# A change to a kernel

A Trainium2 kernel in raw Bass. Each change is traced through the code before it is run; then its result is given, and at the end why.

## The inputs

From the reference program:

~~~python
D_MODEL = 2048
BATCH = 1
SEQ = 256
DEPTH = 1
DEC_BATCH = 8
DEC_SEQ = 8
PAST_LEN = 2048
PAGE_SIZE = 128
ATT_HEADS = 8
HEAD_DIM = 128
D_ATT = ATT_HEADS * HEAD_DIM
D_CONV = D_MODEL - D_ATT
CONV_WIDTH = 3
DIL_PAIRS = ((128, 1), (512, 4), (2048, 16))
ATT_WINDOW = max(w for w, _ in DIL_PAIRS)
BAND_BLOCK = 128
ROPE_THETA = 10000.0
PEER_HEADS = 8
N_SUBKEYS = 128
N_EXPERTS = N_SUBKEYS * N_SUBKEYS
PEER_KEY_DIM = 256
PEER_TOPK = 16
PEER_TOKEN_BLOCK = 128
PLE_DIM = 256
DEEPNORM_ALPHA = (2.0 * DEPTH) ** 0.25
DEEPNORM_BETA = (8.0 * DEPTH) ** -0.25
LN_EPS = 1e-5
kernel_name = "hymba_dilated_conv_peer_decoder_step"
_drawn_inputs = setup_inputs
def setup_inputs(seed: int = 0) -> dict:
    key = jax.random.key(seed)
    ks = jax.random.split(key, 24)
    nrm = lambda k, shape, s: jax.random.normal(k, shape, jnp.float32) * s
    n_buf = min(ATT_WINDOW, PAST_LEN)
    d_in = 3 * D_ATT + 3 * D_CONV
    return {
        "x_prompt": nrm(ks[0], (BATCH, SEQ, D_MODEL), 1.0),
        "x_sample": nrm(ks[1], (DEC_BATCH, DEC_SEQ, D_MODEL), 1.0),
        "state_attn_k": nrm(ks[2], (DEPTH, DEC_BATCH, n_buf, ATT_HEADS, HEAD_DIM), 1.0),
        "state_attn_v": nrm(ks[3], (DEPTH, DEC_BATCH, n_buf, ATT_HEADS, HEAD_DIM), 1.0),
        "state_conv": nrm(ks[4], (DEPTH, DEC_BATCH, CONV_WIDTH - 1, D_CONV), 1.0),
        "p_prompt": nrm(ks[5], (DEPTH, BATCH, SEQ, PLE_DIM), 1.0),
        "p_sample": nrm(ks[6], (DEPTH, DEC_BATCH, DEC_SEQ, PLE_DIM), 1.0),
        "w_in": nrm(ks[7], (DEPTH, D_MODEL, d_in), D_MODEL ** -0.5),
        "w_conv": nrm(ks[8], (DEPTH, CONV_WIDTH, D_CONV), CONV_WIDTH ** -0.5),
        "w_out": nrm(ks[9], (DEPTH, D_MODEL, D_MODEL), D_MODEL ** -0.5 * DEEPNORM_BETA),
        "ln1_g": 1.0 + nrm(ks[10], (DEPTH, D_MODEL), 0.01),
        "ln1_b": nrm(ks[11], (DEPTH, D_MODEL), 0.01),
        "peer_wq": nrm(ks[12], (DEPTH, D_MODEL, PEER_HEADS * PEER_KEY_DIM), D_MODEL ** -0.5),
        "peer_subkeys": nrm(ks[13], (DEPTH, 2, N_SUBKEYS, PEER_KEY_DIM // 2), (PEER_KEY_DIM // 2) ** -0.5),
        "peer_u": nrm(ks[14], (DEPTH, N_EXPERTS, D_MODEL), D_MODEL ** -0.5),
        "peer_v": nrm(ks[15], (DEPTH, N_EXPERTS, D_MODEL), DEEPNORM_BETA),
        "ln2_g": 1.0 + nrm(ks[16], (DEPTH, D_MODEL), 0.01),
        "ln2_b": nrm(ks[17], (DEPTH, D_MODEL), 0.01),
        "ple_gate": nrm(ks[18], (DEPTH, D_MODEL, D_MODEL), D_MODEL ** -0.5),
        "ple_proj": nrm(ks[19], (DEPTH, PLE_DIM, D_MODEL), PLE_DIM ** -0.5),
    }
def setup_inputs(seed=0):
    import zlib
    import numpy as np
    out = dict(_drawn_inputs(seed))
    spreads = {}
    factors = {}
    for name, (base, spread) in spreads.items():
        noise = np.random.default_rng([zlib.crc32(name.encode()), seed]).standard_normal(out[name].shape)
        drawn = base * np.exp(spread * noise) if base else spread * noise
        out[name] = __import__('jax').numpy.asarray(drawn.astype(out[name].dtype))
    for name, factor in factors.items():
        out[name] = (out[name] * factor).astype(out[name].dtype)
    return out
~~~

## The kernel

This version passes the check below. Parts that the changes do not touch are left out, as marked.

~~~python
import concourse.bass as bass
from concourse import mybir
from contextlib import ExitStack
D = 2048
HEADS, DH = 8, 128
DA = HEADS * DH
DC = D - DA
TP, NB, NS = 256, 8, 8
TS = NB * NS
N = TS + TP
PAST = 2048
KT = D // 128
# ... lines 13 to 15 left out
TILES = [(0, TS), (TS, 128), (TS + 128, 128)]
# ... lines 17 to 19 left out
CW = 512
KP = 4
PPC = KT // KP
GA, RA = 96, 8
OLD = 16 * GA
GB, RB = 128, 4
OLD_COLS, LAST_COLS = GA * RA, GB * RB
OLD_T, LAST_T = OLD_COLS // 128, LAST_COLS // 128
# ... lines 28 to 34 stand in the diff
IN_CHUNKS = (0, 1, 2, 3, 4, 5, 6, 7, 10, 11, 8, 9)
NSLOT = 7
DSLOT = 3
PAIRS = PH * TOPK
PE_ROWS = tuple(7 * i + 1 for i in range(18))
VEC_ROWS = [(1, j) for j in range(PAIRS) if j not in PE_ROWS] + [(2, j) for j in range(PAIRS)]
R1, NPE = PAIRS - len(PE_ROWS), len(PE_ROWS)
HALF = D // 2
EG = 4
GROUPS = 2 * 128 // EG
PIECES = 2 * NK
# ... lines 46 to 51 stand in the diff
SCORES = [(t, g, 4 * (g % 2) + t - 1) for g in range(4) for t in (1, 2)] + [(0, g, g) for g in range(2)]
T_ROUNDS = [(T_ALL, 8), (T_MID, 4), (T_LAST, 4)]
def decoder_step(nc, x_p, x_s, st_k, st_v, k_parts, v_parts, st_c, p_p, p_s, w_in, w_conv, w_out, ln1_g, ln1_b,
# ... lines 55 to 64 left out
    KB = 1024
# ... lines 66 to 71 left out
    oks = o_ks.rearrange("a b n h d -> (a b) n (h d)")
# ... lines 73 to 83 left out
    def at(name, shape, dt, off):
        used.append(name)
        return nc.alloc_sbuf_tensor_at(name, shape, dt, offset=BASE + off)
    raw = at("w_raw", [128, 2, KP, CW], f32, 0)
    whi = at("w_hi", [128, 2, KP, CW], f32r, 16 * KB)
    wlo = at("w_lo", [128, 2, KP, CW], f32r, 32 * KB)
    zrows = at("conv_rows_out", [2 + 2 * NB, DC], f32, 72 * KB + 8 * ZW * 4)
    sc0 = at("decode_peer_scores", [128, NF // 2, NK], f32, 40 * KB)
    cand0 = at("decode_candidates", [128, PH, TOPK, TOPK], f32, 64 * KB)
    hot0 = at("decode_one_hot", [128, PH, TOPK, TOPK], f32, 72 * KB)
# ... lines 94 to 100 stand in the diff
    gm = at("gate_matrix", [128, 2 * 128, NK], f32, 0)
    plew = at("ple_weights", [128, 2, D], f32, 0)
    ples = at("ple_out_early", [128, 3, D], f32, 16 * KB)
    pleo = at("ple_out", [128, 3, D], f32, 16 * KB)
    graw = at("gate_w_raw", [128, 2, KP, CW], f32, 40 * KB)
    ghi = at("gate_w_hi", [128, 2, KP, CW], f32r, 56 * KB)
    ln2 = at("ln2_gain_bias", [128, 2, D], f32, 160 * KB)
    thi2 = at("out_T_hi", [128, KT, TP], f32r, 88 * KB)
    tlo2 = at("out_T_lo", [128, KT, TP], f32r, 104 * KB)
    dec2 = at("out_decode_T", [128, KT, 2 * TS], f32r, 120 * KB)
# ... lines 111 to 114 left out
    qkv_s = at("qkv_decode", [TS, 3 * DA], f32, 96 * KB)
    qs = at("q_T_decode", [128, HEADS, TS], f32, 108 * KB)
    ks = at("k_T_decode", [128, HEADS, TS], f32, 110 * KB)
    qp = at("q_T_prompt", [128, HEADS, TP], f32, 112 * KB)
    kp = at("k_T_prompt", [128, HEADS, TP], f32, 120 * KB)
    xt = at("x_tokens", [128, 3, D], f32, 128 * KB)
    rtmp = at("rope_products", [128, 4, DA], f32, 128 * KB)
    psm = at("prompt_scores", [128, 2, 3, 128], f32, 144 * KB)
    ppt = at("prompt_probs_T", [128, 2, 3, 128], f32, 147 * KB)
    att = at("attention_T", [128, HEADS, N], f32, 128 * KB)
    ssm = at("decode_scores", [128, SCOLS], f32, 138 * KB)
# ... lines 126 to 131 stand in the diff
    ring = [at(f"expert_rows{i}", [128, D], f32, (152 if i < DSLOT else 96 - 24) * KB + i * 8 * KB) for i in range(NSLOT)]
    xd2 = at("decode_out_tokens", [128, D], f32, 152 * KB)
    xt2 = at("prompt_out_tokens", [128, 2, D], f32, 0)
    prow = [at(f"transposed_expert_rows{i}", [128, D], f32, a * KB) for i, a in enumerate((72, 184))]
    rowT = at("expert_rows_T", [128, KT, 128], f32, 176 * KB)
    tokT = at("prompt_tokens_T", [128, KT, 128], f32, 64 * KB)
# ... lines 138 to 185 left out
    ident = small("identity", [128, 128], f32, 4)
# ... lines 187 to 189 left out
    nmx = small("neg_row_max", [128, 2, 2], f32, 4)
# ... lines 191 to 197 left out
    cosb = small("rope_cos", [128, 3, DH // 2], f32, 4)
    sinb = small("rope_sin", [128, 3, DH // 2], f32, 4)
# ... lines 200 to 214 left out
    hdot = small("dots", [128, 3, 128], f32, 4)
    eT = small("expert_parts_T", [128, 2, 2, 128], f32, 4)
    aT = small("expert_weights_T", [128, 128], f32, 4)
# ... lines 218 to 224 stand in the diff
        sem = lambda name: ctx.enter_context(nc.semaphore(name))
        xd_in = sem("x_decode_in")
        x_in, c_in, c2_in = sem("x_in"), sem("consts_in"), sem("late_consts_in")
        w_in_s = [sem("w_slot0_in"), sem("w_slot1_in")]
        w_hi_ready, w_lo_ready, w_used = sem("w_hi_ready"), sem("w_lo_ready"), sem("w_used")
        acc_free = sem("acc_free")
        tp_done, th_ready, tl_ready = sem("transposed"), sem("t_hi_ready"), sem("t_lo_ready")
        dec_T = sem("decode_T_spread")
        small_T, small_ok = sem("small_transposed"), sem("small_copied")
        dstep = sem("dve_step")
        z_pad = sem("z_pad_set")
        rope_ok = sem("rope_done")
        zl_ready, zl_T, zl_out = sem("conv_rows_ready"), sem("conv_rows_T"), sem("conv_rows_copied")
        conv_m, conv_hi = sem("conv_ready"), sem("conv_hi_ready")
        qk_T, qk_ok = sem("qk_transposed"), sem("qk_copied")
        s_score, s_neg, s_exp, s_prob = sem("p_scores"), sem("p_negmax"), sem("p_exp"), sem("p_probs")
        s_pT, s_pok, s_pv, s_po = sem("p_probs_T"), sem("p_probs_T_ok"), sem("p_out"), sem("p_out_copied")
        kv_in = [sem(f"cache_part_slot{i}_in") for i in range(KVS)]
# ... lines 243 to 259 left out
        idx_ok, u_free, d_free = sem("experts_known"), sem("prompt_row_done"), sem("decode_row_done")
# ... lines 261 to 279 left out
        gsum_a, gsum_d = sem("gate_half_copied"), sem("gate_halves_added")
        out_s, kvcopy = sem("outputs_written"), sem("cache_copied")
        zrow_s = sem("conv_rows_written")
# ... lines 283 to 289 stand in the diff
        slot_of = lambda n: (n + DSLOT) % NSLOT
        W_MAIN, W_GATE = (raw, whi, wlo), (graw, ghi, glo)
        ydec = xt[:, 0, :]
# ... lines 293 to 327 left out
        def _(sp):
            copied = [0]
            def copies(count):
                n = (PAST - NS) * DA // 128
                for _ in range(count):
                    i = copied[0]
                    copied[0] += 1
                    src, dst = ((kst, oks), (vst, ovs))[i // 8 % 2]
                    b, j = i // 16, i % 8
                    s = src[b, NS:PAST, :].rearrange("n d -> (n d)").rearrange("(p m) -> p m", m=n)
                    o = dst[b, 0:PAST - NS, :].rearrange("n d -> (n d)").rearrange("(p m) -> p m", m=n)
                    sp.dma_start(o[16 * j:16 * j + 16, :], s[16 * j:16 * j + 16, :]).then_inc(kvcopy, 16)
            def load_piece(w, q, pc, slot, bufs=W_MAIN):
                if pc >= 2:
                    sp.wait_ge(w_lo_ready, pc - 1)
                sp.dma_start(bufs[0][:, slot, :, :].rearrange("p k c -> p (k c)"), w[q]).then_inc(w_in_s[slot], 16)
# ... lines 344 to 347 left out
            sp.dma_start(ident[:, :], c_ident).then_inc(xd_in, 16)
# ... lines 349 to 352 left out
            sp.dma_start(crow[:, :], st_c.rearrange("a b j d -> (a b j) d")).then_inc(c_in, 16)
            sp.dma_start(subn[:, :, :], subkeys.rearrange("a q k c -> k (a q) c")).then_inc(c_in, 16)
            for dst, src in ((cosb, c_cos), (sinb, c_sin), (mp_add, c_mp_add), (mp_mul, c_mp_mul),
                             (ms_add, c_ms_add), (ms_mul, c_ms_mul), (mc_add, c_mc_add),
                             (mc_mul, c_mc_mul), (iota, c_iota)):
                sp.dma_start(dst[...], src).then_inc(c2_in, 16)
            with nc.allow_non_contiguous_dma(reason="3072 weights, once"):
                sp.dma_start(cw[:, :, :], w_conv.rearrange("a j (f p) -> p (a j) f", p=128)).then_inc(c2_in, 16)
            def load_w(pc):
                w, q = (w_in, IN_CHUNKS[pc // PPC] * PPC + pc % PPC) if pc < 48 else (w_out, pc - 48)
                load_piece(w, q, pc, pc % 2)
            def load_part(n):
                b, i = divmod(n, 2 * PARTS)
                if n >= KVS:
                    sp.wait_ge(kv_used, n - KVS + 1)
                src = k_parts[b * PARTS + i] if i < PARTS else v_parts[b * PARTS + i - PARTS]
                sp.dma_start(kv[n % KVS][:, :], src).then_inc(kv_in[n % KVS], 16)
            copies(3)
            for pc in range(2, 24):
                load_w(pc)
                copies((2, 2, 2, 1)[pc % 4])
            load_w(24)
# ... lines 375 to 397 stand in the diff
                        load_part(part[0])
                        part[0] += 1
            def next_piece():
                load_w(piece[0])
                piece[0] += 1
            next_piece()
            for b in range(NB):
                next_parts()
                next_piece()
                next_piece()
# ... lines 408 to 414 stand in the diff
            sp.wait_ge(kv_used, 2 * PARTS * NB)
            sp.wait_ge(zrow_s, 32)
            sp.wait_ge(att_lo, 2)
            sp.dma_start(xt[:, 1:3, :], xp_v).then_inc(x_in, 16)
            sp.dma_start(xt[0:TS, 0, :], xs_v).then_inc(x_in, 16)
            for k in range(piece[0] - 48, PPC):
# ... lines 421 to 432 left out
            sp.wait_ge(w_lo_ready, 80)
            sp.dma_start(plew[:, :, :], wple_v).then_inc(ple_in, 16)
            sp.wait_ge(w_used, 80)
# ... lines 436 to 440 left out
            v_rows = v_tab.rearrange("(k p) (h c) -> p k h c", p=128, h=2)
            for m in range(PIECES):
# ... lines 443 to 450 stand in the diff
                if m >= RL:
                    sp.wait_ge(vd_used, m - RL + 1)
# ... lines 453 to 466 left out
            for c in range(4):
                sp.wait_ge(fin_ok, c + 1)
                cc = slice(c * CW, (c + 1) * CW)
                sp.dma_start(yp_v[:, :, cc], xt2[:, :, cc]).then_inc(out_s, 16)
                sp.dma_start(ys_v[:, cc], xd2[0:TS, cc]).then_inc(out_s, 16)
            sp.wait_ge(out_s, 16 * (2 + 2 * NB + 8))
            sp.wait_ge(kvcopy, 16 * 8 * 2 * NB)
        @block.gpsimd
        def _(pool):
            def low(pc, slot, bufs):
                pool.wait_ge(w_hi_ready, pc + 1)
                r_, h_, l_ = (b[:, slot, :, :] for b in bufs)
                nc.gpsimd.tensor_tensor(l_, r_, h_.bitcast(f32), ALU.subtract).then_inc(w_lo_ready, 1)
# ... lines 480 to 493 left out
            for n, (t, j) in enumerate(VEC_ROWS):
# ... lines 495 to 502 left out
                if n >= NSLOT:
                    pool.wait_ge(u_free, n - NSLOT + 1)
                pool.indirect_dma_start(ring[slot_of(n)][:, :], None, u_tab,
                                        bass.IndirectOffsetOnAxis(idx_p[:, t - 1, j:j + 1], 0)).then_inc(u_in[slot_of(n)], 16)
            def decode_row(i):
                if i < DSLOT:
                    pool.wait_ge(u_free, max(n for n in range(len(VEC_ROWS)) if slot_of(n) == i) + 1)
# ... lines 510 to 523 left out
        def _(act):
            A = nc.scalar.activation
            def hi(pc, slot, bufs=W_MAIN):
                act.wait_ge(w_in_s[slot], (pc - slot) * 8 + 16)
                if not (isinstance(pc, int) and pc < 2):
                    act.wait_ge(w_used, pc - 1)
                A(bufs[1][:, slot, :, :], bufs[0][:, slot, :, :], ACT.Copy).then_inc(w_hi_ready, 1)
            def his(first, count):
                with act.Fori(0, count // 2) as i:
                    for slot in range(2):
                        hi(i * 2 + (first + slot), slot)
            def transposed_hi(use, first=0, last=12):
                for n in range(first, last):
                    t, g, bank = T_ROUNDS[use][0][n]
                    c0, r = TILES[t]
                    act.wait_ge(tp_done, use * 12 + n + 1)
                    A(T_part(use, t, g, 0),
                      PS[:, bank, :].rearrange("p (a c) -> p a c", a=4)[:, :, 0:r], ACT.Copy).then_inc(th_ready, 1)
            transposed_hi(0, 0, 4)
            hi(0, 0)
            transposed_hi(0, 4, 12)
            act.wait_ge(small_T, 1)
            A(zbuf[:, :, Z0:ZW].rearrange("p f (b j) -> p f b j", b=NB)[:, :, :, 0:2],
              PS[:, 4, 0:128].rearrange("p (f b j) -> p f b j", f=8, b=NB), ACT.Copy).then_inc(small_ok, 1)
            act.wait_ge(small_T, 2)
# ... lines 549 to 561 stand in the diff
                A(psm[:, e, 0, :], psm[:, e, 0, :], ACT.Exp, bias=nmx[:, e, 0:1], scale=SCALE)
                A(psm[:, e, 1:3, :], psm[:, e, 1:3, :], ACT.Exp, bias=nmx[:, e, 1:2], scale=SCALE).then_inc(s_exp, 1)
            prompt_exp(0)
            for h in range(HEADS):
                e = h % 2
                if h + 1 < HEADS:
# ... lines 568 to 573 stand in the diff
            def prob_copies(b):
                act.wait_ge(d_pT, b + 1)
                A(pta[:, :, :].rearrange("p a c -> p (a c)"), PS[:, 0, 0:OLD_T * 64], ACT.Copy).then_inc(d_pok, 1)
                A(ptb[:, :, :].rearrange("p a c -> p (a c)"), PS[:, 1, 0:256], ACT.Copy)
                A(ptc[:, :], PS[0:TS, 1, 256:320], ACT.Copy).then_inc(d_pok, 1)
            def out_copies(b):
                act.wait_ge(kv_used, 2 * PARTS * (b + 1))
# ... lines 581 to 587 stand in the diff
            next_hi()
            next_hi()
            for b in range(NB):
# ... lines 591 to 595 left out
                if b == NB - 2:
                    act.wait_ge(zl_T, 1)
                    A(zrows[:, :], PS[0:2 + 2 * NB, 0:2, :].rearrange("p a c -> p (a c)"), ACT.Copy).then_inc(zl_out, 1)
# ... lines 599 to 601 left out
            act.wait_ge(w_used, 48)
            for i in range(2):
                A(dec[:, 4 * i:4 * i + 4, 0:TS], att[:, 4 * i:4 * i + 4, 0:TS], ACT.Copy)
                A(thi[:, 4 * i:4 * i + 4, TS:N], att[:, 4 * i:4 * i + 4, TS:N], ACT.Copy).then_inc(att_hi, 1)
            next_hi()
            act.wait_ge(conv_m, 1)
            A(thi[:, 8:16, TS:N], ubuf[:, :, 0:TP], ACT.Copy).then_inc(conv_hi, 1)
            for b in range(NB):
                A(dec[:, 8:16, b * NS:(b + 1) * NS], ubuf[:, :, Z0 + 10 * b:Z0 + 10 * b + NS], ACT.Copy).then_inc(conv_hi, 1)
# ... lines 611 to 621 left out
            def score_copy(n):
                act.wait_ge(sc_psum, n + 1)
                t, g, bank = SCORES[n]
# ... lines 625 to 627 left out
                A(dst.rearrange("p a c -> p (a c)"), PS[:, bank, :], ACT.Copy).then_inc(sc_ok, 1)
            def query_copies(c):
                act.wait_ge(w_used, 64 + 4 * (c + 1))
# ... lines 631 to 659 left out
            def one_hots(g):
                n, c0 = g // (GROUPS // 2), EG * (g % (GROUPS // 2))
# ... lines 662 to 691 left out
            def ple_T_copy(t):
                c0, r = TILES[t]
# ... lines 694 to 751 left out
            for m in range(PIECES):
# ... lines 753 to 755 left out
                if m % 2 == 0:
                    if k >= ST:
                        act.wait_ge(vd_used, 2 * (k - ST) + 2)
                    A(ghs[:, k % ST, :], gm[:, :, k], ACT.Copy).then_inc(ah_ok, 1)
# ... lines 760 to 762 left out
                if m == 0:
                    act.wait_ge(u_free, len(VEC_ROWS))
                A(vhi[m % HS][:, :], vrl[m % RL][:, :], ACT.Copy).then_inc(vh_ok, 1)
# ... lines 766 to 773 left out
            def sigmoids(c, bank):
                act.wait_ge(w_used, c * PPC + 84)
                if not (isinstance(c, int) and c == 0):
                    act.wait_ge(fin_ok, c)
                A(gsig[0:TS, 0, :], PS[0:TS, bank, :], ACT.Copy).then_inc(gsum_a, 1)
# ... lines 779 to 788 left out
        def _(dve):
            V = nc.vector
            step = [0]
            def link(ins, base=None):
                step[0] += 1
                ins.then_inc(dstep, 1)
                dve.wait_ge(dstep, step[0] if base is None else base + step[0])
            def transposed_lo(use, first=0, last=12):
                for n in range(first, last):
                    t, g, bank = T_ROUNDS[use][0][n]
                    c0, r = TILES[t]
                    dve.wait_ge(th_ready, use * 12 + n + 1)
                    V.tensor_tensor(T_part(use, t, g, 1),
                                    PS[:, bank, :].rearrange("p (a c) -> p a c", a=4)[:, :, 0:r],
# ... lines 803 to 809 stand in the diff
                dve.wait_ge(w_used, 4 * (c + 1))
                cc = slice(c * CW, (c + 1) * CW)
                V.tensor_scalar(qkv_s[:, cc], PS[0:TS, 4 * (c % 2), :], 1.0, None, ALU.mult)
                for t in (1, 2):
# ... lines 814 to 843 stand in the diff
                    dve.wait_ge(small_ok, 1)
                for j in range(4):
                    m = V.tensor_scalar(ubuf[:, 4 * (c - 6) + j, 0:N], PS[:, 4 + j, 0:N], 1.0, None, ALU.mult)
                m.then_inc(acc_free, 1)
            def conv_inputs(c):
                dve.wait_ge(w_used, 4 * (c + 1))
                dve.wait_ge(acc_free, 8)
                for j in range(4):
                    f = 4 * (c - 8) + j
                    ps = PS[:, 4 + j, :]
                    V.tensor_tensor(zbuf[:, f, 2:Z0], ps[:, TS:N], ubuf[:, f, TS:N], ALU.mult)
                    m = V.tensor_tensor(zbuf[:, f, Z0:ZW].rearrange("p (b j) -> p b j", b=NB)[:, :, 2:2 + NS],
                                        ps[:, 0:TS].rearrange("p (b s) -> p b s", b=NB),
                                        ubuf[:, f, 0:TS].rearrange("p (b s) -> p b s", b=NB), ALU.mult)
                m.then_inc(acc_free, 1)
            def convolution():
                dve.wait_ge(acc_free, 10)
# ... lines 861 to 874 left out
            def conv_gates(c):
                dve.wait_ge(w_used, 4 * (c + 1))
# ... lines 877 to 882 left out
                m.then_inc(acc_free, 1)
            def prompt_max(h):
# ... lines 885 to 890 left out
                V.tensor_scalar(nmx[:, e, :], mx[:, 0:2], -SCALE, None, ALU.mult).then_inc(s_neg, 1)
            prompt_max(0)
            for h in range(HEADS):
# ... lines 894 to 901 left out
                for q, (a, b) in enumerate(((0, 128), (128, 384))):
                    m = V.scalar_tensor_tensor(out=w[:, a:b], in0=w[:, a:b], scalar=1.0, in1=mp_mul[:, a:b],
                                               op0=ALU.mult, op1=ALU.mult, accum_out=rs[:, q:q + 1])
                link(m)
                link(V.reciprocal(rs[:, 2:4], rs[:, 0:2]))
                V.tensor_scalar(w[:, 0:128], w[:, 0:128], rs[:, 2:3], None, ALU.mult)
                link(V.tensor_scalar(w[:, 128:384], w[:, 128:384], rs[:, 3:4], None, ALU.mult))
# ... lines 909 to 914 stand in the diff
            dve.wait_ge(s_po, HEADS)
            V.memset(mx[:, 1:2], 0.0).then_inc(d_oread, 1)
            def pad_queries(b):
                col = slice(b * NS, (b + 1) * NS)
                for h in range(HEADS):
                    m = V.tensor_scalar(qpad[:, h, (h % 2) * NS:(h % 2 + 1) * NS], qs[:, h, col], 1.0, None, ALU.mult)
# ... lines 921 to 926 left out
            def masked_max(b):
                dve.wait_ge(d_score, b + 1)
                if b > 0:
                    dve.wait_ge(d_pT, b)
                V.tensor_tensor(ssm[:, 0:512], PS[:, 0, :], ms_add[:, 0:512], ALU.add)
                V.tensor_tensor(ssm[:, 512:832], PS[:, 1, 0:320], ms_add[:, 512:832], ALU.add)
                link(V.tensor_tensor(ssm[:, 832:SCOLS], PS[:, 2, :], ms_add[:, 832:SCOLS], ALU.add))
                link(V.reduce_max(mx[:, 0:1], ssm[:, :], AX))
                V.tensor_scalar(nmx[:, 0, 0:1], mx[:, 0:1], -SCALE, None, ALU.mult).then_inc(d_neg, 1)
                if b + 1 < NB:
                    pad_queries(b + 1)
# ... lines 938 to 946 left out
            def decode_out(b):
                dve.wait_ge(d_oT, b + 1)
                o = PS[:, 3, 256:320].rearrange("p (g i s) -> p i g s", g=2, s=NS)
                V.tensor_scalar(att[:, :, b * NS:(b + 1) * NS].rearrange("p (i g) s -> p i g s", i=4), o, 1.0, None,
                                ALU.mult).then_inc(d_oread, 1)
            pad_queries(0)
# ... lines 953 to 980 stand in the diff
            masked_max(7)
            normalise(7)
# ... lines 983 to 985 left out
            for i in range(2):
                dve.wait_ge(att_hi, i + 1)
                V.tensor_tensor(dec[:, 4 * i:4 * i + 4, TS:2 * TS], att[:, 4 * i:4 * i + 4, 0:TS],
                                dec[:, 4 * i:4 * i + 4, 0:TS].bitcast(f32), ALU.subtract)
                V.tensor_tensor(tlo[:, 4 * i:4 * i + 4, TS:N], att[:, 4 * i:4 * i + 4, TS:N],
                                thi[:, 4 * i:4 * i + 4, TS:N].bitcast(f32), ALU.subtract).then_inc(att_lo, 1)
            conv_gates(11)
            dve.wait_ge(acc_free, 12)
# ... lines 994 to 996 left out
            for b in range(NB):
                cc = slice(b * NS, (b + 1) * NS)
# ... lines 999 to 1002 left out
            for c in range(4):
                dve.wait_ge(w_used, 48 + 4 * (c + 1))
                cc = slice(c * CW, (c + 1) * CW)
# ... lines 1006 to 1010 left out
                V.tensor_tensor(xt[0:TS, 0, cc], xt[0:TS, 0, cc], PS[TS:128, 4 * (c % 2), :], ALU.add).then_inc(acc_free, 1)
                dve.wait_ge(acc_free, 13 + c)
# ... lines 1013 to 1015 left out
            def layer_norm(n, t, gb, stats=True):
# ... lines 1017 to 1024 left out
                V.tensor_scalar(vst_[0:r, :], mv[0:r, 1:2], EPS, None, ALU.add).then_inc(var_ok, 1)
# ... lines 1026 to 1058 left out
            def top_candidates(sel, r, h1):
                h0 = 0
                _, top, topi, topf, ctop, cidx, _, _, _, cand, _ = sel
# ... lines 1062 to 1077 left out
            def top_ranks(sel, r, h1):
                h0 = 0
                _, _, _, _, ctop, cidx, cint, cflt, _, cand, _ = sel
# ... lines 1081 to 1090 left out
            def top_select(sel, r, h1, q):
                h0 = 0
                _, _, _, topf, _, _, _, cflt, esel, _, hot = sel
# ... lines 1094 to 1114 left out
            def gate_sums(n, t):
# ... lines 1116 to 1118 left out
                sums = ctop if t == 0 else esum
# ... lines 1120 to 1159 left out
            def one_hots(g):
                n, c0 = g // (GROUPS // 2), EG * (g % (GROUPS // 2))
# ... lines 1162 to 1234 left out
            def centre(n, t, parts):
# ... lines 1236 to 1239 left out
                for c, x in enumerate(parts):
                    cc = slice(c * w, (c + 1) * w)
# ... lines 1242 to 1275 left out
            sums = [[PS[:, b, :] for b in OUT_BANKS[t]] for t in range(2)]
# ... lines 1277 to 1288 left out
            for c in range(4):
                dve.wait_ge(gsum_a, c + 1)
                V.tensor_tensor(gsig[0:TS, 0, :], gsig[0:TS, 0, :], PS[TS:128, 4 * (c % 2), :], ALU.add).then_inc(gsum_d, 1)
                dve.wait_ge(sig_ok, c + 1)
                cc = slice(c * CW, (c + 1) * CW)
# ... lines 1294 to 1302 left out
        def _(pe):
            MM, TR = nc.tensor.matmul, nc.tensor.transpose
            def transposes(use, first=0, last=12):
                plan, again = T_ROUNDS[use]
                for n in range(first, last):
                    t, g, bank = plan[n]
                    r = TILES[t][1]
                    if n >= again and plan[n][2] == plan[n - again][2]:
                        pe.wait_ge(tl_ready, use * 12 + n - again + 1)
                    for j in range(4):
                        src = out_tile(t) if use == 2 else xt[0:r, t, :]
                        m = TR(PS[:, bank, 128 * j:128 * j + r], src[:, (4 * g + j) * 128:(4 * g + j + 1) * 128],
                               ident[0:r, 0:r])
                    m.then_inc(tp_done, 1)
            def split_mm(out, lhs, rhs, start, stop):
                (lh, ll), (rh, rl) = lhs, rhs
# ... lines 1319 to 1329 stand in the diff
                        c0, r = TILES[t][0] - base, TILES[t][1]
                        if t == 0:
                            MM(PS[:, bank, :], d[:, q, :], whi[:, s, kk, :], start=(q == 0), stop=False)
                            m = MM(PS[:, bank, :], d[:, q, :], wlo[:, s, kk, :], start=False, stop=(q == KT - 1))
# ... lines 1334 to 1351 stand in the diff
                        for k in range(PPC):
                            if k == 0 and free0:
                                pe.wait_ge(acc_free, i * 2 + (cc0 + h - 1))
                            piece(i * 8 + (cc0 * 4 + h * 4 + k), k, 4 * h)
# ... lines 1356 to 1361 left out
            for f in range(8):
                m = TR(PS[:, 4, f * 16:(f + 1) * 16], crow[:, f * 128:(f + 1) * 128], ident[0:16, 0:16])
            m.then_inc(small_T, 1)
            pe.wait_ge(tl_ready, 6)
            for q in range(2):
                m = TR(PS[:, 5, q * 128:(q + 1) * 128], subn[:, q, :], ident[:, :])
# ... lines 1368 to 1387 stand in the diff
                for t in range(2):
# ... lines 1389 to 1398 stand in the diff
                    pe.wait_ge(s_neg, h + 2)
                    prompt_scores(h + 3)
                pe.wait_ge(s_prob, h + 1)
# ... lines 1402 to 1417 stand in the diff
                    pe.wait_ge(acc_free, c)
                feature_piece(done[0], k, 4)
                done[0] += 1
            def batch_scores(b):
                pe.wait_ge(q_pad, b + 1)
                for i, (bank, c0) in enumerate(((0, 0), (0, 256), (1, 0), (2, 0), (2, 256))):
                    n = b * 2 * PARTS + i
                    keys = kv[n % KVS][:, :].rearrange("p (h c) -> p h c", h=HEADS)
                    pe.wait_ge(kv_in[n % KVS], 16 * (n // KVS + 1))
# ... lines 1427 to 1436 left out
            def prob_transposes(b):
                pe.wait_ge(d_prob, b + 1)
                rows = ident[:, :].rearrange("p (i x) -> p i x", i=4)[:, :, 0:2 * NS]
# ... lines 1440 to 1443 left out
                MM(PS[0:TS, 1, 256:320], ssm[:, 768:832], rows, start=True, stop=True).then_inc(d_pT, 1)
            def batch_outputs(b):
                pe.wait_ge(d_oread, b + 1)
                for i in range(PARTS):
                    n = b * 2 * PARTS + PARTS + i
                    vals = kv[n % KVS][:, :].rearrange("p (a c) -> p a c", a=2)
# ... lines 1450 to 1457 left out
                    pe.wait_ge(kv_in[n % KVS], 16 * (n // KVS + 1))
# ... lines 1459 to 1464 left out
            def out_transposes(b):
                pe.wait_ge(d_out, b + 1)
                picks = ident[:, :].rearrange("p (i x) -> p i x", i=4)
                for g in range(2):
                    m = MM(PS[:, 3, 256 + 32 * g:288 + 32 * g], osb[:, g * DH:(g + 1) * DH],
                           picks[:, :, g * NS:(g + 1) * NS], start=True, stop=True)
# ... lines 1471 to 1476 stand in the diff
                    out_transposes(b - 1)
                next_feature()
                next_feature()
# ... lines 1480 to 1494 left out
            for h in range(2):
                if h == 1:
                    pe.wait_ge(acc_free, 12)
# ... lines 1498 to 1503 left out
            for h in range(2):
                pe.wait_ge(acc_free, 13 + h)
# ... lines 1506 to 1511 left out
            def peer_scores(n):
                t, g, bank = SCORES[n]
                c0, r = TILES[t]
# ... lines 1515 to 1534 left out
            def part_transposes(n):
                pe.wait_ge(e_ok, n + 1)
                src = head_values(n + 1)[1]
# ... lines 1538 to 1569 left out
            def row_block_T(i, q):
                if q >= 2:
                    pe.wait_ge(pt_ok, 4 * i + q + 3)
                if i < 0:
                    src = xt[:, 1, :]
                else:
                    src = prow[i % 2][:, :]
# ... lines 1577 to 1602 left out
            for n in range(12):
                c, t = divmod(n, 3)
                c0, r = TILES[t]
# ... lines 1606 to 1648 left out
            for m in range(PIECES):
# ... lines 1650 to 1653 left out
                for t in range(2):
                    tc = slice(t * 128, (t + 1) * 128)
                    for c in range(2):
                        cc = slice(c * CW, (c + 1) * CW)
# ... lines 1658 to 1718 left out
def kernel(**inputs):
# ... lines 1720 to 1725 left out
    def give(name, a):
        a = _np.ascontiguousarray(a)
        arrays[name] = a
        args.append(nc.dram_tensor(name, a.shape, _mybir.dt.from_np(a.dtype), kind="ExternalInput").ap())
# ... lines 1730 to 1751 left out
    for i, shape in enumerate(_OUTS):
        args.append(nc.dram_tensor(f"out_{i}", shape, _mybir.dt.float32, kind="ExternalOutput").ap())
# ... lines 1754 to 1756 left out
~~~

## The check

Each version is built for the chip and then run in the instruction-level simulator with its race detector on. The run must end, and the outputs must be finite and agree with the reference within bounds. A version can fail by a data race, a semaphore race, a deadlock, NaN or inf, wrong values, a read of memory that it has not written, or a refusal by the build. The simulator fills memory that was never written with NaN and refuses most reads of bytes that still belong to an earlier tile. The race detector takes semaphore waits and drains, with what follows from them, as order. Queue order serves between TensorE's matmuls and transposes, except in the row-tile case below; on another engine it does not order a compute instruction's write after an earlier compute instruction's read, whatever the distance. It also counts as data races, when nothing orders them, two engines on one PSUM bank and 32-partition quadrant, reads included; two matmuls from different row tiles of one tiling mode into one bank and quadrant; and two Pool instructions in which different Q7 cores both read or both write the same 16 partitions, the cores being counted from each operand's start partition. A wait on an engine's compute instruction covers its earlier compute instructions. Most reads of SBUF or PSUM bytes last written under another tensor's name are refused, padding included.

## Change 1, to the kernel above

~~~diff
--- before.py
+++ after.py
@@ -28,7 +28,7 @@
 PARTS, OLD_P = 5, 3
 KV_AT = (96, 112, 120, 48, 56, 64, 144)
 KVS = len(KV_AT)
-GAP = (1, 0, 1, 1, 0, 1, 1, 1)
+GAP = (0, 0, 0, 0, 0, 0, 1, 1)
 SCOLS = GA * RA + TS + GB * RB
 ZW = 2 + TP + NB * (2 + NS)
 Z0 = 2 + TP
@@ -46,6 +46,7 @@
 RL, HS, ST = 5, 3, 3
 T_ALL = [(t, g, (4 * t + g) % 8) for t in range(3) for g in range(4)]
 T_MID = [(t, g, g + (4 if t else 0)) for t in range(3) for g in range(4)]
+QK_BANKS = (3, 7)
 OUT_BANKS = ((0, 1, 4, 5), (2, 3, 6, 7))
 T_LAST = [(t, g, OUT_BANKS[t // 2][g]) for t in range(3) for g in range(4)]
 BUILD_BANKS = (2, 3, 6, 7)
@@ -94,7 +95,7 @@
     qkv_p = at("qkv_prompt", [128, 2, 3 * DA], f32, 48 * KB)
     ubuf = at("conv_u", [128, 8, ZW], f32, 72 * KB)
     zbuf = at("conv_z", [128, 8, ZW], f32, 72 * KB + 8 * ZW * 4)
-    crow = at("conv_state_rows", [2 * NB, DC], f32, 72 * KB)
+    crow = at("conv_state_rows", [2 * NB, DC], f32, 96 * KB)
     kv = [at(f"cache_part{i}", [128, 2 * DA], f32, a * KB) for i, a in enumerate(KV_AT)]
     ln1 = at("ln1_gain_bias", [128, 2, D], f32, 48 * KB)
     qpt = at("peer_queries", [128, NF, N], f32, 64 * KB)
@@ -126,6 +127,7 @@
     pta = at("probs_T_old", [128, OLD_T, 64], f32, 93 * KB + 256)
     ptb = at("probs_T_last", [128, LAST_T, 64], f32, 94 * KB + 768)
     ptc = at("probs_T_new", [TS, 64], f32, 143 * KB + 256)
+    dec0 = at("decode_in_T", [128, KT, 2 * TS], f32r, 72 * KB)
     dec = at("decode_T", [128, KT, 2 * TS], f32r, 108 * KB)
     thi = at("act_T_hi", [128, KT, N], f32r, 152 * KB)
     tlo = at("act_T_lo", [128, KT, N], f32r, 172 * KB)
@@ -218,7 +220,7 @@
     ghs = small("gate_matrix_hi", [128, ST, 2 * 128], f32r, 4)
     gls = small("gate_matrix_lo", [128, ST, 2 * 128], f32r, 4)
     assert BASE + off[0] <= 229344, off[0]
-    subn = at("subkeys_rows", [128, 2, 128], f32, 76 * KB + 512)
+    subn = at("subkeys_rows", [128, 2, 128], f32, 100 * KB + 512)
     ctx = ExitStack()
     with ctx:
         PS = ctx.enter_context(nc.psum_tensor("psum", [128, 8, 512], f32))
@@ -283,7 +285,7 @@
         def T_part(use, t, g, low):
             k4, (c0, r) = slice(4 * g, 4 * g + 4), TILES[t]
             if t == 0 and use != 1:
-                return (dec2 if use == 2 else dec)[:, k4, TS * low:TS * (low + 1)]
+                return (dec2 if use == 2 else dec0)[:, k4, TS * low:TS * (low + 1)]
             if use == 2:
                 return (thi2, tlo2)[low][:, k4, c0 - TS:c0 - TS + r]
             return (thi, tlo)[low][:, k4, c0:c0 + r]
@@ -375,23 +377,29 @@
             load_w(25)
             sp.wait_ge(rope_ok, 1)
             sp.dma_start(okp, qkv_p[:, :, DA:2 * DA]).then_inc(out_s, 16)
+            for b in range(NB):
+                sp.dma_start(oks[b, PAST - NS:PAST, :], qkv_s[b * NS:(b + 1) * NS, DA:2 * DA]).then_inc(out_s, 16)
+            copies(6)
+            sp.wait_ge(out_s, 16 * (1 + NB))
+            sp.wait_ge(qk_T, 16)
+            load_part(0)
+            load_w(26)
+            sp.wait_ge(acc_free, 6)
             sp.dma_start(ovp, qkv_p[:, :, 2 * DA:3 * DA]).then_inc(out_s, 16)
             for b in range(NB):
-                sp.dma_start(oks[b, PAST - NS:PAST, :], qkv_s[b * NS:(b + 1) * NS, DA:2 * DA]).then_inc(out_s, 16)
                 sp.dma_start(ovs[b, PAST - NS:PAST, :], qkv_s[b * NS:(b + 1) * NS, 2 * DA:3 * DA]).then_inc(out_s, 16)
-            load_w(26)
             load_w(27)
-            copies(14)
-            sp.wait_ge(out_s, 16 * (2 + 2 * NB))
-            sp.wait_ge(qk_T, 16)
-            load_part(0)
+            copies(2)
             sp.wait_ge(s_score, HEADS)
             load_part(1)
             load_part(2)
+            load_w(28)
+            load_w(29)
+            sp.wait_ge(out_s, 16 * (2 + 2 * NB))
             sp.wait_ge(s_po, HEADS)
             for n in range(3, KVS):
                 load_part(n)
-            part, piece = [KVS], [28]
+            part, piece = [KVS], [30]
             def next_parts():
                 for _ in range(PARTS):
                     if part[0] < 2 * PARTS * NB:
@@ -408,7 +416,6 @@
                 next_parts()
                 if GAP[b]:
                     next_piece()
-                copies(1)
             sp.wait_ge(zl_out, 1)
             sp.dma_start(o_cp.rearrange("a b j d -> (a b j) d"), zrows[0:2, :]).then_inc(zrow_s, 16)
             sp.dma_start(o_cs.rearrange("a b j d -> (a b j) d"), zrows[2:2 + 2 * NB, :]).then_inc(zrow_s, 16)
@@ -443,8 +450,11 @@
                 if m == 0:
                     sp.wait_ge(x_acc, 1)
                 if m == 2:
+                    sp.wait_ge(u_free, len(VEC_ROWS) - 3)
+                    copies(8)
                     sp.wait_ge(x_acc, 2)
                 if m == 3:
+                    copies(6)
                     sp.wait_ge(ab_mm, GROUPS)
                 if m == 4:
                     sp.wait_ge(x_acc, 3)
@@ -549,13 +559,18 @@
             A(subT[:, :, :], PS[:, 5, 0:256].rearrange("p (a c) -> p a c", a=2), ACT.Copy).then_inc(small_ok, 1)
             hi(1, 1)
             act.wait_ge(tl_ready, 4)
-            A(thi[:, :, 0:TS], dec[:, :, 0:TS].bitcast(f32), ACT.Copy)
-            A(tlo[:, :, 0:TS], dec[:, :, TS:2 * TS].bitcast(f32), ACT.Copy).then_inc(dec_T, 1)
-            his(2, 24)
-            for j in range(16):
+            A(thi[:, :, 0:TS], dec0[:, :, 0:TS].bitcast(f32), ACT.Copy)
+            A(tlo[:, :, 0:TS], dec0[:, :, TS:2 * TS].bitcast(f32), ACT.Copy).then_inc(dec_T, 1)
+            his(2, 20)
+            def head_copies(j):
+                bank = QK_BANKS[j % 2]
                 act.wait_ge(qk_T, j + 1)
-                A((qs, ks)[j % 2][:, j // 2, :], PS[:, 2 + j % 6, 0:TS], ACT.Copy)
-                A((qp, kp)[j % 2][:, j // 2, :], PS[:, 2 + j % 6, TS:N], ACT.Copy).then_inc(qk_ok, 1)
+                A((qs, ks)[j % 2][:, j // 2, :], PS[:, bank, 0:TS], ACT.Copy)
+                A((qp, kp)[j % 2][:, j // 2, :], PS[:, bank, TS:N], ACT.Copy).then_inc(qk_ok, 1)
+            for k in range(PPC):
+                for j in range(4 * k, 4 * k + 4):
+                    head_copies(j)
+                hi(22 + k, k % 2)
             def prompt_exp(h):
                 e = h % 2
                 act.wait_ge(s_neg, h + 1)
@@ -568,6 +583,8 @@
                     prompt_exp(h + 1)
                 act.wait_ge(s_pT, h + 1)
                 A(ppt[:, e, :, :].rearrange("p a c -> p (a c)"), PS[:, 2 + e, 0:384], ACT.Copy).then_inc(s_pok, 1)
+                if e == 1:
+                    hi(26 + h // 2, (h // 2) % 2)
             def exps(b):
                 act.wait_ge(d_neg, b + 1)
                 A(ssm[:, :], ssm[:, :], ACT.Exp, bias=nmx[:, 0, 0:1], scale=SCALE).then_inc(d_exp, 1)
@@ -581,7 +598,7 @@
                 for i in range(4):
                     m = A(osb[32 * i:32 * i + 16, :], PS[32 * i:32 * i + 16, 3, 0:256], ACT.Copy)
                 m.then_inc(d_out, 1)
-            nxt = [26]
+            nxt = [30]
             def next_hi():
                 hi(nxt[0], nxt[0] % 2)
                 nxt[0] += 1
@@ -803,7 +820,8 @@
                                     T_part(use, t, g, 0).bitcast(f32), ALU.subtract).then_inc(tl_ready, 1)
             def prompt_out(h):
                 dve.wait_ge(s_pv, h + 1)
-                V.tensor_scalar(att[:, h, TS:N], PS[:, 4 + h % 2, 0:TP], 1.0, None, ALU.mult).then_inc(s_po, 1)
+                sums = PS[:, 0:4, 384:512].rearrange("p (t e) c -> p e t c", e=2)[:, h % 2, :, :]
+                V.tensor_scalar(att[:, h, TS:N].rearrange("p (t c) -> p t c", t=2), sums, 1.0, None, ALU.mult).then_inc(s_po, 1)
             V.memset(zbuf[:, :, 0:2], 0.0).then_inc(z_pad, 1)
             transposed_lo(0)
             def token_copies(c):
@@ -814,30 +832,35 @@
                     m = V.tensor_scalar(qkv_p[:, t - 1, cc], PS[:, 4 * (c % 2) + t, :], 1.0, None, ALU.mult)
                 link(m)
                 V.tensor_tensor(qkv_s[:, cc], qkv_s[:, cc], PS[TS:128, 4 * (c % 2), :], ALU.add).then_inc(acc_free, 1)
-            def rope(t):
-                r = TILES[t][1]
-                hd = 2 * HEADS
-                src = (qkv_s[:, 0:2 * DA] if t == 0 else qkv_p[:, t - 1, 0:2 * DA]).rearrange("p (h d) -> p h d", h=hd)
-                x1, x2 = src[:, :, 0:DH // 2], src[:, :, DH // 2:DH]
-                cb = cosb[0:r, t, :].unsqueeze(1).broadcast_to([r, hd, DH // 2])
-                sb_ = sinb[0:r, t, :].unsqueeze(1).broadcast_to([r, hd, DH // 2])
-                tm = [rtmp[0:r, j, :].rearrange("p (h d) -> p h d", h=hd) for j in range(4)]
-                for j, (a, b) in enumerate(((x1, cb), (x2, sb_), (x2, cb), (x1, sb_))):
-                    m = V.tensor_tensor(tm[j], a, b, ALU.mult)
-                link(m)
-                V.tensor_tensor(x1, tm[0], tm[1], ALU.subtract)
-                link(V.tensor_tensor(x2, tm[2], tm[3], ALU.add))
+            def rope(c):
+                hd = 4
+                cc = slice(c * CW, (c + 1) * CW)
+                dve.wait_ge(acc_free, c + 1)
+                halves, products = [], []
+                for t in range(3):
+                    r = TILES[t][1]
+                    src = (qkv_s[:, cc] if t == 0 else qkv_p[:, t - 1, cc]).rearrange("p (h d) -> p h d", h=hd)
+                    x1, x2 = src[:, :, 0:DH // 2], src[:, :, DH // 2:DH]
+                    cb = cosb[0:r, t, :].unsqueeze(1).broadcast_to([r, hd, DH // 2])
+                    sb_ = sinb[0:r, t, :].unsqueeze(1).broadcast_to([r, hd, DH // 2])
+                    tm = [rtmp[0:r, j, 256 * t:256 * (t + 1)].rearrange("p (h d) -> p h d", h=hd) for j in range(4)]
+                    for j, (a, b) in enumerate(((x1, cb), (x2, sb_), (x2, cb), (x1, sb_))):
+                        m = V.tensor_tensor(tm[j], a, b, ALU.mult)
+                    halves.append((x1, x2))
+                    products.append(tm)
+                link(m)
+                for (x1, x2), tm in zip(halves, products):
+                    V.tensor_tensor(x1, tm[0], tm[1], ALU.subtract)
+                    m = V.tensor_tensor(x2, tm[2], tm[3], ALU.add)
+                link(m)
             for c in range(4):
                 token_copies(c)
-            dve.wait_ge(acc_free, 4)
-            dve.wait_ge(c2_in, 160)
-            rope(1)
-            rope(2)
+                if c == 0:
+                    dve.wait_ge(c2_in, 160)
+                rope(c)
+            V.memset(nmx[:, :, :], 0.0).then_inc(rope_ok, 1)
             token_copies(4)
-            rope(0)
             token_copies(5)
-            dve.wait_ge(acc_free, 6)
-            V.memset(nmx[:, :, :], 0.0).then_inc(rope_ok, 1)
             def u_copies(c):
                 dve.wait_ge(w_used, 4 * (c + 1))
                 if c == 6:
@@ -909,6 +932,7 @@
                 V.memset(mx[:, 3:4], 0.0).then_inc(s_prob, 1)
                 if h > 0:
                     prompt_out(h - 1)
+            u_copies(6)
             prompt_out(HEADS - 1)
             V.memset(osb[:, :], 0.0)
             link(V.memset(qpad[:, :, :], 0.0))
@@ -953,28 +977,27 @@
             new_masks(0)
             masked_max(0)
             normalise(0)
-            u_copies(6)
+            u_copies(7)
+            masked_max(1)
             decode_out(0)
-            masked_max(1)
             normalise(1)
             masked_max(2)
             decode_out(1)
-            u_copies(7)
             normalise(2)
+            conv_inputs(8)
+            masked_max(3)
             decode_out(2)
-            masked_max(3)
             normalise(3)
-            conv_inputs(8)
+            masked_max(4)
             decode_out(3)
-            masked_max(4)
             normalise(4)
+            conv_inputs(9)
             masked_max(5)
             decode_out(4)
-            conv_inputs(9)
             normalise(5)
             convolution()
+            masked_max(6)
             decode_out(5)
-            masked_max(6)
             normalise(6)
             conv_gates(10)
             decode_out(6)
@@ -1319,11 +1342,11 @@
                 MM(out, lh, rh, start=start, stop=False)
                 MM(out, lh, rl, start=False, stop=False)
                 return MM(out, ll, rh, start=False, stop=stop)
-            def token_piece(pc, k, bank, bufs=W_MAIN, tiles=(0, 1, 2)):
+            def token_piece(pc, k, bank, bufs=W_MAIN, tiles=(0, 1, 2), dm=dec, between=None):
                 pe.wait_ge(w_lo_ready, pc + 1)
                 s = k % 2
                 _, whi, wlo = bufs
-                d, th, tl, base = (dec2, thi2, tlo2, TS) if bufs is W_GATE else (dec, thi, tlo, 0)
+                d, th, tl, base = (dec2, thi2, tlo2, TS) if bufs is W_GATE else (dm, thi, tlo, 0)
                 for kk in range(KP):
                     q = k * KP + kk
                     for t in tiles:
@@ -1334,18 +1357,23 @@
                         else:
                             m = split_mm(PS[:, bank + t, :], (th[:, q, c0:c0 + r], tl[:, q, c0:c0 + r]),
                                          (whi[:, s, kk, :], wlo[:, s, kk, :]), q == 0, q == KT - 1)
-                if 2 in tiles:
+                    if kk == KP - 1 and 2 in tiles:
+                        m.then_inc(w_used, 1)
+                    if between is not None:
+                        between(q)
+            def feature_rows(pc, k, bank, kk):
+                if kk == 0:
+                    pe.wait_ge(w_lo_ready, pc + 1)
+                s, q = k % 2, k * KP + kk
+                for j in range(4):
+                    cc = slice(j * 128, (j + 1) * 128)
+                    m = split_mm(PS[:, bank + j, 0:N], (whi[:, s, kk, cc], wlo[:, s, kk, cc]),
+                                 (thi[:, q, :], tlo[:, q, :]), q == 0, q == KT - 1)
+                if kk == KP - 1:
                     m.then_inc(w_used, 1)
             def feature_piece(pc, k, bank):
-                pe.wait_ge(w_lo_ready, pc + 1)
-                s = k % 2
                 for kk in range(KP):
-                    q = k * KP + kk
-                    for j in range(4):
-                        cc = slice(j * 128, (j + 1) * 128)
-                        m = split_mm(PS[:, bank + j, 0:N], (whi[:, s, kk, cc], wlo[:, s, kk, cc]),
-                                     (thi[:, q, :], tlo[:, q, :]), q == 0, q == KT - 1)
-                m.then_inc(w_used, 1)
+                    feature_rows(pc, k, bank, kk)
             def chunks(piece, cc0, pairs, free0):
                 with pe.Fori(0, pairs) as i:
                     for h in range(2):
@@ -1368,20 +1396,29 @@
             m.then_inc(small_T, 1)
             pe.wait_ge(tl_ready, 12)
             pe.wait_ge(small_ok, 2)
-            for h in range(2):
-                for k in range(PPC):
-                    token_piece(h * 4 + k, k, 4 * h)
-            chunks(token_piece, 2, 2, True)
-            pe.wait_ge(rope_ok, 1)
-            for j in range(16):
-                if j >= 6:
-                    pe.wait_ge(qk_ok, j - 5)
+            def in_piece(pc, k, bank, between=None):
+                token_piece(pc, k, bank, dm=dec0, between=between)
+            def head_transposes(j):
+                if j == 0:
+                    pe.wait_ge(rope_ok, 1)
+                if j >= 2:
+                    pe.wait_ge(qk_ok, j - 1)
                 col = (j % 2) * DA + (j // 2) * DH
                 for t in range(3):
                     c0, r = TILES[t]
                     src = qkv_s[:, col:col + DH] if t == 0 else qkv_p[:, t - 1, col:col + DH]
-                    m = TR(PS[:, 2 + j % 6, c0:c0 + r], src, ident[0:r, 0:r])
+                    m = TR(PS[:, QK_BANKS[j % 2], c0:c0 + r], src, ident[0:r, 0:r])
                 m.then_inc(qk_T, 1)
+            for h in range(2):
+                for k in range(PPC):
+                    in_piece(h * 4 + k, k, 4 * h)
+            chunks(in_piece, 2, 1, True)
+            pe.wait_ge(acc_free, 3)
+            for k in range(PPC):
+                in_piece(16 + k, k, 0)
+            pe.wait_ge(acc_free, 4)
+            for k in range(PPC):
+                in_piece(20 + k, k, 4, head_transposes)
             pe.wait_ge(qk_ok, 16)
             def prompt_scores(h):
                 e = h % 2
@@ -1389,10 +1426,21 @@
                     m = MM(PS[:, e, 128 * t:128 * t + 128 * (t + 1)], qp[:, h, 128 * t:128 * (t + 1)],
                            kp[:, h, 0:128 * (t + 1)], start=True, stop=True)
                 m.then_inc(s_score, 1)
+            rows = [0]
+            def next_rows(count):
+                for _ in range(count):
+                    k, kk = divmod(rows[0], KP)
+                    feature_rows(24 + k, k, 4, kk)
+                    rows[0] += 1
+            pe.wait_ge(acc_free, 5)
             prompt_scores(0)
             prompt_scores(1)
+            pe.wait_ge(dec_T, 1)
+            pe.wait_ge(acc_free, 6)
+            next_rows(1)
             pe.wait_ge(s_neg, 1)
             prompt_scores(2)
+            next_rows(1)
             for h in range(HEADS):
                 e = h % 2
                 if h + 3 < HEADS:
@@ -1402,16 +1450,18 @@
                 for a in range(3):
                     m = TR(PS[:, 2 + e, a * 128:(a + 1) * 128], psm[:, e, a, :], ident[:, :])
                 m.then_inc(s_pT, 1)
+                if h + 1 < HEADS:
+                    next_rows(1)
                 pe.wait_ge(s_pok, h + 1)
                 if h >= 2:
                     pe.wait_ge(s_po, h - 1)
                 vals = lambda t: qkv_p[:, t, 2 * DA + h * DH:2 * DA + (h + 1) * DH]
-                MM(PS[:, 4 + e, 0:128], vals(0), ppt[:, e, 0, :], start=True, stop=True)
-                MM(PS[:, 4 + e, 128:256], vals(0), ppt[:, e, 1, :], start=True, stop=False)
-                MM(PS[:, 4 + e, 128:256], vals(1), ppt[:, e, 2, :], start=False, stop=True).then_inc(s_pv, 1)
-            pe.wait_ge(s_po, HEADS)
-            pe.wait_ge(dec_T, 1)
-            done = [24]
+                MM(PS[:, e, 384:512], vals(0), ppt[:, e, 0, :], start=True, stop=True)
+                MM(PS[:, 2 + e, 384:512], vals(0), ppt[:, e, 1, :], start=True, stop=False)
+                MM(PS[:, 2 + e, 384:512], vals(1), ppt[:, e, 2, :], start=False, stop=True).then_inc(s_pv, 1)
+                if h + 1 < HEADS:
+                    next_rows(1)
+            done = [28]
             def next_feature():
                 c, k = divmod(done[0], PPC)
                 if k == 0:
@@ -1471,6 +1521,7 @@
                 m.then_inc(d_oT, 1)
             next_feature()
             next_feature()
+            pe.wait_ge(s_po, HEADS)
             for b in range(NB):
                 batch_scores(b)
                 if b > 0 and not GAP[b - 1]:
~~~

### Trace

1. The hunks, in order.
- `GAP` drops from 6 to 2 gap pieces.
- `QK_BANKS = (3, 7)` is new.
- `crow` moves to 96 KB, `subn` to 100.5 KB, and `dec0` is new at 72 to 80 KB.
- `T_part` sends the use-0 decode tile to `dec0`.
- SP: K and V output DMAs are split, `load_w(28)` and `load_w(29)` come earlier, `piece` starts at 30, and 14 `copies` move to the V-table loop.
- ACT: reads `dec0`, runs `his(2, 20)`, interleaves `head_copies` with `hi(22..25)`, puts `hi(26..29)` in the prompt loop, and starts `nxt` at 30.
- DVE: `prompt_out` reads banks 0 to 3, columns 384:512. `rope(c)` is per chunk, `rope_ok` comes before `token_copies(4)`, and `u_copies(6)` comes before the last `prompt_out`. The decode order is reshuffled.
- PE: head transposes are interleaved into chunk 5, `feature_rows` of pieces 24 to 27 (banks 4 to 7) go into the prompt loop, PV outputs move, and the `s_po` wait moves.

2. Counts. Copies needed are 8·2·8 = 128. The total is 3 + 39 (pc 2..23: five full cycles of 7 plus 2+2) = 42. Adding 6+2+8+6 gives 64, and the old code gives 42+14+8 = 64. The two sums match, so the remaining 64 come from lines left out. Pieces from 30: 1 + 16 + 2 gaps = 19, ending at piece 48. The old code had 28 + 1 + 16 + 6 = 51, ending at piece 50. The following loop starts at `piece[0] - 48`, so it adapts. PE starts at `done = [28]`: 2 + 16 + 2 = 20 reaches 48, if the omitted gap lines call `next_feature` once per gap. `next_rows` runs 2 + 7 + 7 = 16 = 4 pieces × `KP`.

3. Does `dec0` (72 to 80 KB) collide? `qkv_p` is 2·3072·4 = 24 KB, so 48 to 72 KB. `ubuf` has ZW = 338, so 10816 bytes from 72 KB, and it overlaps `dec0`. `zbuf` starts at 73728+10816 = 84544, past 81920. `ubuf` is first written in `u_copies(6)` after `w_used` ≥ 28. That covers the PE reads of `dec0` (pieces up to 23), and ACT's copy through `pe.wait_ge(dec_T, 1)` before the first feature row.

4. `crow` at 96 to 100 KB and `subn` at 100.5 to 101.5 KB lie inside `qkv_s` (96 to 108 KB). PE reads both in the small transposes before piece 0. `token_copies(0)` waits `w_used` ≥ 4, which covers those earlier PE instructions.

5. `rtmp` (128 to 144 KB) overlaps `xt`. `rope(0)` writes after `w_used` ≥ 4, which covers the PE transposes of `xt`. It uses columns up to 768 of 1024. The next `rope` overwrites `tm` only after `link(m)` on the last reader. `dve.wait_ge(acc_free, c + 1)` covers the final `qkv_s` add. Chunks 0 to 3 are q and k, four heads each, with the same halves as before.

6. Head transposes in chunk 5. Chunk 5 accumulates in banks 4, 5, 6 and chunk 4 in 0, 1, 2, so banks 3 and 7 are free. A transpose clears written-bits only in its own bank. Transpose j waits `qk_ok` ≥ j−1, which is the copy of j−2, the same bank. `qs`, `ks`, `qp`, `kp` (108 to 128 KB) no longer meet the input decode tile, which is now `dec0`.

7. Is there a cycle there? ACT order is heads 0-3, `hi(22)`, heads 4-7, `hi(23)`, and so on. Heads 0-3 fall in piece 20 and heads 4-7 in piece 21. Piece 21 needs `hi(21)`, which is in `his`. `hi(22)` needs `w_used` ≥ 21, given at kk = 3 of piece 20. Piece 22 needs `hi(22)`, which precedes heads 4-7, and piece 23 needs `hi(23)`, which precedes heads 8-11. `hi(25)` needs `w_used` ≥ 24 and `load_w(25)`, issued before SP's `rope_ok` wait. `rope_ok` needs only `w_used` ≥ 16 of PE. No cycle forms.

8. Prompt loop, weights. Piece 24 is rows 0-3, piece 25 rows 4-7 (h=1 to h=2), and piece 26 starts at row 8 in h=3 after the transposes. `hi(26)` follows ACT's copy for h=1 and needs `w_used` ≥ 25 (row 3, end of h=0). `hi(27)` at h=3 needs 26 (end of h=2). Row 12 is at h=5. `hi(28)` at h=5 needs 27 (end of h=4) and `load_w(28)`. That load follows `s_score` ≥ 8, given at h=4, and `w_lo_ready` ≥ 27. `hi(29)` needs 28 (end of h=6). Every wait can be met.

9. Banks 4 to 7 for feature rows: `acc_free` ≥ 6 frees chunk 5 and `qk_ok` ≥ 16 frees bank 7. `acc_free` ≥ 5 frees banks 0 to 2 before the scores.

10. PV outputs now share banks with scores and transposes. Scores write columns 0:128 and 128:384 of bank e. PV writes column 384:512 of banks e and 2+e. `"p (t e) c -> p e t c"` with e = h%2 picks banks e and 2+e, so the values match. The Trainium skill, "PSUM — Partial Sum Buffer", states that two engines on one bank and quadrant collide even at disjoint columns. All these accesses span 128 partitions.

11. PE iteration h begins with `wait s_neg ≥ h+2` and `prompt_scores(h + 3)` into bank (h+1)%2 = (h−1)%2. DVE's `prompt_out(h - 1)` reads that bank. It sits at the end of DVE iteration h, after `then_inc(s_prob, 1)` for h, and waits `s_pv` ≥ h. Take h = 1. PE finishes PV(0), giving `s_pv` = 1, and runs one feature row. It waits `s_neg` ≥ 3, the increment of `prompt_max(2)`, then writes scores(4) into bank 0. DVE reads bank 0 in `prompt_out(0)` once `s_pv` ≥ 1.

12. Does `s_neg` ≥ 3 cover `prompt_out(0)`? The place of `prompt_max(h+1)` in the loop is left out. The printed tail of the loop ends with `prompt_out(h - 1)`, so any `prompt_max` call of iteration h precedes it. With one head of lookahead, `prompt_max(2)` is in iteration 1, before `prompt_out(0)`. With none, ACT's `prompt_exp(h + 1)` still comes ahead of the `s_pT` wait: the copy for head 0 needs `prompt_max(1)` and `s_prob` ≥ 1, and `prompt_out(0)` needs that copy. Order max(2) after `prompt_out(0)` is then still possible, since max(2) would open iteration 2. But `prompt_max(0)` before the loop points to lookahead, so iteration h calls max(h+1).

13. Under that order the wait does not cover the read. The only `s_po` wait is `if h >= 2: pe.wait_ge(s_po, h - 1)`, placed after the scores. In the other direction, `prompt_out(0)` waits only on PV(0), which precedes scores(4). So scores(4) and `prompt_out(0)` are unordered on bank 0. The old banks 4 and 5 held no scores, which is why the passing code needed no such wait.

14. A second case rests on the same order. PV(0) writes bank 0 after `s_pok` ≥ 1 and `s_prob` ≥ 1. `prompt_max(2)` reads scores(2) in bank 0 in DVE iteration 1, and PE has waited only `s_neg` ≥ 2. Unless an omitted wait closes it, this pair is unordered too.

15. Remaining places. Transposes of head h+1 into bank 2+e wait `s_prob` ≥ h+2, which follows `prompt_out(h-1)` on DVE, so they are ordered. `load_part(0)` into 96 to 104 KB holds q and k only and waits for the 9 K DMAs and `qk_T` ≥ 16. `u_copies(6)` needs `w_used` ≥ 28, given at h=6. `pe.wait_ge(s_po, HEADS)` guards banks 0 to 3 before `batch_scores`.

16. Weighing. Memory moves, counts (with what step 2 leaves to left-out lines) and the wait graph close on printed lines. The bank sharing of steps 11 to 14 does not. The PE write of scores and the DVE read in `prompt_out` meet on banks 0 and 1 with no wait between them, provided `prompt_max` runs one head ahead. The forecast is a PSUM bank race early in the prompt attention loop.

Verdict before the run: it fails with a data race (chance of passing: 10 in 100).

### Result

The version failed with a data race.

~~~text
PsumBankConflict: PSUM bank conflict (core 0): PE WRITE(psum) and the earlier DVE READ(psum) both use PSUM bank 0, partitions 0-31, and nothing orders them: the earlier instruction is DVE instruction #125 and engine PE is only synchronized with DVE instructions through #124.
Prior Instruction I-5980 : DVE TensorTensor wait:S[p_scores]>=3 out=[dt.float32@prompt_scores_90_set:[[768, 128], [1, 384]]] in=[dt.float32@psum_set:[[4096, 128], [1, 384]], dt.bfloat16@prompt_mask_add_168_set:[[384, 128], [1, 384]]] op=AluOpType.add  update:S[dve_step]++1
Current Instruction I-10173 :  PE Matmult wait:S[p_probs_T_ok]>=1 out=[dt.float32@psum_set+384:[[4096, 128], [1, 128]]] in=[dt.float32@prompt_probs_T_91_set:[[768, 128], [1, 128]], dt.float32@qkv_prompt_56_set+2048:[[6144, 128], [1, 128]]] start_tensor_calc=True stop_tensor_calc=True tile_size=(128, 128) tile_position=(0, 0) 
~~~

## Trying a fix

Step 14 found it: PE's `s_pok` ≥ 1 write at `psum_set+384` is PV(0), and DVE #125 (`p_scores` ≥ 3) is `prompt_max(2)`'s bank-0 read; PE reaches only #124. PV(h) needs `s_neg` ≥ h+3. Step 11's race needs `s_po` ≥ h before `prompt_scores(h + 3)`.

~~~diff
--- before.py
+++ after.py
@@ -1446,4 +1446,6 @@
                 if h + 3 < HEADS:
                     pe.wait_ge(s_neg, h + 2)
+                    if h > 0:
+                        pe.wait_ge(s_po, h)
                     prompt_scores(h + 3)
                 pe.wait_ge(s_prob, h + 1)
@@ -1454,4 +1456,6 @@
                     next_rows(1)
                 pe.wait_ge(s_pok, h + 1)
+                if h + 2 < HEADS:
+                    pe.wait_ge(s_neg, h + 3)
                 if h >= 2:
                     pe.wait_ge(s_po, h - 1)
~~~

Both DVE readers of banks 0 and 1 now finish before the next PE write there. A deadlock is the new risk: `prompt_max(h + 2)` likely needs only earlier scores and transposes, and `prompt_out(h - 1)` needs PV(h-1), so both waits can be met. Feature-row waits stay reachable. The left-out lines of `prompt_max` and a second fault in the reordered decode loop remain the main doubts. Chance of passing: 75 in 100.

The patched version passed the check.

The run confirms that the two added waits together clear the reported conflict and that neither deadlocks; the patched version was not run on a chip. The patch cures the fault. PV(h) now waits for the maximum of head h+2, and `prompt_scores(h + 3)` for `prompt_out(h - 1)`. Neither wait was run alone. The forecast guessed at left-out lines of `prompt_max`; the pass bears it out.

## Why change 1 failed

The rule is in the message and in the Trainium skill, "PSUM — Partial Sum Buffer": two engines on one bank and quadrant collide even at disjoint columns. Where the two accesses overlap in time, a run on a chip ends with error status 1004, and the reader mostly gets wrong data. The original kernel wrote these outputs to banks `4 + e`, which held no scores.

The trace in hindsight. Step 14 named the reported pair but ranked it second, behind steps 11 to 13 (scores of head 4 against `prompt_out(0)`). That pair comes later on PE, and no run reported it. In the patched version PV(0) waits for `prompt_max(2)`, and `prompt_out(0)` waits for PV(0). Since that version ran to its end, `prompt_max(2)` comes before `prompt_out(0)` on DVE, as step 12 supposed, and its `s_neg` increment cannot cover that read. So step 13 holds.

Step 2 miscounts the copies: pc 2..23 gives five cycles of 7 plus 2+1, so 38 and not 39. The printed sums are then 41 before the changed lines and 63 in both versions, which leaves 65 to left-out lines. The two sums still match, and the slip has no part in the fault.

Steps 12 to 14 guessed the place of `prompt_max` in left-out lines, and step 2 assumed left-out `copies` and gap calls. The message settles that no omitted wait closes step 14. The patched version's pass supports, in simulation, that the totals with the left-out lines are sufficient.

To carry over. When a matmul output is moved into spare columns of a PSUM bank that another engine reads or writes, list every access to that bank by any engine. For each pair from two engines that share a 32-partition quadrant, find an order by semaphore waits or drains, or by what follows from them. Disjoint columns in one bank and quadrant give no protection.
